# A change to a kernel

A Trainium2 kernel in Tile for eight cores. Each change is traced through the code before it is run; then its result is given, and at the end why.

## The inputs

From the reference program:

~~~python
D_MODEL = 2048
BATCH = 1
SEQ = 256
DEPTH = 2
N_META = 16
ATTN_HEADS = 16
ATTN_HEAD_DIM = 64
ATTN_WIDTH = ATTN_HEADS * ATTN_HEAD_DIM
Q_BLOCK = 128
CONV_WIDTH = D_MODEL - ATTN_WIDTH
CONV_K = 3
PROJ_WIDTH = 3 * ATTN_WIDTH + ATTN_HEADS + 3 * CONV_WIDTH
S5_GROUP = 16
S5_GROUPS = D_MODEL // S5_GROUP
S5_STATE = 64
S5_MIN_DECAY = 1e-4
S5_DT_MIN = 1e-3
S5_DT_MAX = 1e-1
FFN_HIDDEN = int(math.ceil(8 * D_MODEL / 3 / 256) * 256)
NORM_EPS = 1e-6
N_EVEN = (DEPTH + 1) // 2
N_ODD = DEPTH // 2
kernel_name = "fox_shortconv_s5_hybrid_trunk"
~~~

The reference program's inputs, by name, type and shape, before any split over the cores:

~~~text
x: bfloat16 [1, 256, 2048]
meta_tokens: bfloat16 [16, 2048]
norm_g: bfloat16 [2, 4, 2048]
ab_w_in: bfloat16 [1, 2048, 6160]
ab_b_f: bfloat16 [1, 16]
ab_conv_w: bfloat16 [1, 3, 1024]
ab_conv_b: bfloat16 [1, 1024]
ab_w_o: bfloat16 [1, 2048, 2048]
s5_a_re: bfloat16 [1, 128, 64]
s5_a_im: bfloat16 [1, 128, 64]
s5_log_step: bfloat16 [1, 128]
s5_b_re: bfloat16 [1, 128, 64, 16]
s5_b_im: bfloat16 [1, 128, 64, 16]
s5_c_re: bfloat16 [1, 128, 16, 64]
s5_c_im: bfloat16 [1, 128, 16, 64]
s5_d: bfloat16 [1, 2048]
s5_w_glu1: bfloat16 [1, 2048, 2048]
s5_w_glu2: bfloat16 [1, 2048, 2048]
ffn_w_gate: bfloat16 [2, 2048, 5632]
ffn_w_up: bfloat16 [2, 2048, 5632]
ffn_w_down: bfloat16 [2, 5632, 2048]
~~~

## The kernel

This version passes the check below. Parts that the changes do not touch are left out, as marked.

~~~python
import numpy as np
from concourse import mybir, bass
from concourse.masks import make_identity
AF = mybir.ActivationFunctionType
ALU = mybir.AluOpType
AX = mybir.AxisListType
BF = mybir.dt.bfloat16
F32 = mybir.dt.float32
AXES = ("core_a", "core_b", "hbm")
L = 272
LR = 256
NCH = 34
LNEXP = "natural_log_exp_and_others"
EPS = 1e-6
def input_shard_spec():
    ax = AXES
    return {
# ... lines 18 to 28 left out
        "s5_d": (None, ax),
        "s5_w_glu1": (None, None, ax),
        "s5_w_glu2": (None, None, ax),
        "ffn_w_gate": (None, None, ax),
        "ffn_w_up": (None, None, ax),
# ... lines 34 to 52 stand in the diff
    GROUP = [list(range(8))]
    out = outs[0]
    def tt(eng, o, a, b, op):
        return eng.tensor_tensor(out=o, in0=a, in1=b, op=op)
    def mul(eng, o, a, b):
        return tt(eng, o, a, b, ALU.mult)
    def add(eng, o, a, b):
        return tt(eng, o, a, b, ALU.add)
    def sub(eng, o, a, b):
        return tt(eng, o, a, b, ALU.subtract)
    def ts(eng, o, a, s1, op0, s2=None, op1=None):
        if op1 is None:
            return eng.tensor_scalar(out=o, in0=a, scalar1=s1, scalar2=None, op0=op0)
        return eng.tensor_scalar(out=o, in0=a, scalar1=s1, scalar2=s2, op0=op0, op1=op1)
    def stt(o, a, s, b, op0, op1):
        return V.scalar_tensor_tensor(out=o, in0=a, scalar=s, in1=b, op0=op0, op1=op1)
    def act(o, a, f, **kw):
        return S.activation(out=o, in_=a, func=f, **kw)
    import contextlib
    stack = contextlib.ExitStack()
    with stack:
        cp = stack.enter_context(tc.sbuf_pool(name="const", bufs=1))
        wp = stack.enter_context(tc.sbuf_pool(name="wts", bufs=1))
# ... lines 76 to 83 stand in the diff
            return ap_.tile(shape or [128, L], dt, name=name, tag="f1", bufs=14)
        def hb(name, shape=None, dt=BF):
            return ap_.tile(shape or [128, L], dt, name=name, tag="hb", bufs=8)
        def c1(name, shape, dt=F32):
            return ap_.tile(shape, dt, name=name, tag="c1", bufs=6)
        pp = stack.enter_context(tc.psum_pool(name="ps", bufs=1))
        def acc(name, dt=F32):
# ... lines 91 to 119 stand in the diff
        colb = {"q": 0, "k": 1024, "v": 2048, "gc": 3072 + 16 + 1024, "xc": 3072 + 16 + 2048, "gb": 3072 + 16}
        slot = {"q": (0, 0), "k": (0, 1), "v": (1, 0), "gc": (1, 1), "xc": (2, 0), "gb": (2, 1)}
        def load_in(n):
# ... lines 123 to 141 stand in the diff
        SY.dma_start(out=s5ab[8:16, :], in_=ins["s5_a_im"][0].rearrange("(q r) p -> q (r p)", r=2))
        lsb = cp.tile([128, 8], BF, name="lsb")
        lsv = ins["s5_log_step"].rearrange("o (q r) -> r o q", r=2)
        for r in range(2):
            SY.dma_start(out=lsb[64 * r:64 * r + 64, :], in_=lsv[r].broadcast_to([64, 8]))
        bw = cp.tile([128, 2, 8, 16], BF, name="bw")
        for ri, n in enumerate(("s5_b_re", "s5_b_im")):
            bv = ins[n][0].rearrange("(q r) p h -> r p q h", r=2)
            for r in range(2):
                SY.dma_start(out=bw[64 * r:64 * r + 64, ri], in_=bv[r])
        cw_in = cp.tile([128, 2, 2, 64], BF, name="cw_in")
        for ri, n in enumerate(("s5_c_re", "s5_c_im")):
            SY.dma_start(out=cw_in[:, ri], in_=ins[n][0].rearrange("(t g) h p -> (g h) t p", t=2))
# ... lines 155 to 180 stand in the diff
        invd = cp.tile([8, 128], F32, name="invd")
        V.memset(invd[:], 1.0 / 2048.0)
        onesb = cp.tile([128, 1], BF, name="onesb")
        V.memset(onesb[:], 1.0)
# ... lines 185 to 188 left out
        epsc = cp.tile([128, 1], F32, name="epsc")
        V.memset(epsc[:], EPS)
        ones1 = f1("ones1", [2, L])
        V.memset(ones1[:], 1.0)
        hpi = cp.tile([128, 1], F32, name="hpi")
        V.memset(hpi[:], float(np.pi / 2))
# ... lines 195 to 241 stand in the diff
        ts(V, zf[:], zf[:], bfc[:], ALU.add)
        az = f1("az", [2, L])
        act(az[:], zf[:], AF.Abs)
        act(az[:], az[:], AF.Exp, scale=-1.0)
        act(az[:], az[:], AF.Ln, bias=1.0)
        mnz = f1("mnz", [2, L])
        ts(V, mnz[:], zf[:], 0.0, ALU.min)
# ... lines 249 to 312 stand in the diff
        stt(cv[:], zc[:, 2:L + 2], cwf[:, 2:3], cv[:], ALU.mult, ALU.add)
        mul(V, cv[:], cv[:], r0b[:])
# ... lines 315 to 328 stand in the diff
        agS = [ap_.tile([24, L], F32, name=f"agS{i}") for i in range(5)]
# ... lines 330 to 339 stand in the diff
            st = pp.tile([1, 512], F32, name=name, tag="ms", bufs=2)
            for i, s in enumerate(srcs):
                T.matmul(st[0:1, 0:n], lhsT=onesb[:], rhs=s, start=(i == 0), stop=(i == len(srcs) - 1))
            sb = f1("stsb", [1, L])
            V.tensor_copy(out=sb[0:1, 0:n], in_=st[0:1, 0:n])
            return sb
        def bcast_sum(ag, n, name):
            ps = pp.tile([128, 512], F32, name=name, tag="ms", bufs=2)
            T.matmul(ps[:, 0:n], lhsT=invd[:], rhs=ag[0:8, 0:n], start=True, stop=True)
            return ps
        def ag_send(cc, dst, src, sem, pat, **sizes):
            return cc.remote_dma_broadcast_einops(dst, src, remote_sem=sem, repeat=pat, sizes=sizes or None)
        def mixer_out(cc, sems, mps, n, base, agm, agsA, agsB, gi, base_u, hown, pre, extra=None):
# ... lines 353 to 358 left out
            i0 = ag_send(cc, agm[:, :, 0, 0:n], mgg[:, 0, 0:n], sems[0], "R p f -> S p R f")
            sb = colsum([msq[:, t, 0:n] for t in range(2)], n, pre + "cs")
            i1 = ag_send(cc, agsA[0:8, 0:n], sb[0:1, 0:n], sems[1], "R p f -> S (R p) f")
            i2 = ag_send(cc, agm[:, :, 1, 0:n], mgg[:, 1, 0:n], sems[2], "R p f -> S p R f")
            for t in range(2):
                act(mg[:, t, 0:n], mps[t], AF.Copy, scale=Go[:, 4 * gi + 1, t:t + 1])
            if extra:
# ... lines 366 to 383 stand in the diff
            add(V, h1[:, :, 0:n], h1[:, :, 0:n], hown)
            hsq = f1(pre + "hsq", [128, 2, L], BF)
            act(hsq[:, :, 0:n], h1[:, :, 0:n], AF.Square)
            sb2 = colsum([hsq[:, t, 0:n] for t in range(2)], n, pre + "cs2")
            i3 = ag_send(cc, agsB[0:8, 0:n], sb2[0:1, 0:n], sems[3], "R p f -> S (R p) f")
            cc.wait_inc(sems[3], i3, acquire=[agsB[0:8, 0:n]])
            rp2 = bcast_sum(agsB, n, pre + "rp2")
            shh = f1(pre + "shh")
            V.tensor_copy(out=shh[:, 0:n], in_=rp2[:, 0:n])
            r2 = rstd_from(rp2[:, 0:n], n, "r2")
            return u2, h1, r2, shh
        KORD = [2 * r + t for t in range(2) for r in range(8)]
        def ffn_hidden(cc, sems, u2, r2, n, wgu, agH, pre, extra=None):
            incs = []
            S.preload_act_table_set("silu_and_others")
            def mm(ps, c0, k):
                T.matmul(ps[:, 0:n], lhsT=wgu[:, k, c0:c0 + 128], rhs=u2[:, k, 0:n], start=(k == 0), stop=(k == 15))
            def finish(t, gp, up):
                if t < 5:
                    m, ga, ua, rr = 128, gp[:, 0:n], up[:, 0:n], r2[:, 0:n]
                else:
                    m, ga, ua, rr = 64, gp[0:64, 0:n], gp[64:128, 0:n], r2[64:128, 0:n]
                g1 = f1("g1")
                u1 = f1("u1")
                mul(V, g1[:m, 0:n], ga, r2[:m, 0:n])
                act(g1[:m, 0:n], g1[:m, 0:n], AF.Silu)
                mul(V, u1[:m, 0:n], ua, rr)
                hd = hb("hd")
                mul(V, hd[:m, 0:n], g1[:m, 0:n], u1[:m, 0:n])
                if t < 5:
                    dst = agH[:, 8 * t:8 * t + 8, 0:n]
                    incs.append((ag_send(cc, dst, hd[:, 0:n], sems[t], "R p f -> S p R f"), dst))
                else:
                    dst = agH[:, 40:44, 0:n]
                    incs.append((ag_send(cc, dst, hd[:64, 0:n], sems[t], "R (a p) f -> S (R p) a f", a=4), dst))
            head = [(acc(pre + "g"), acc(pre + "u")) for _ in range(2)]
            for k in KORD:
                for t in range(2):
                    mm(head[t][0], 128 * t, k)
                    mm(head[t][1], 768 + 128 * t, k)
            for t in range(2):
                finish(t, *head[t])
            if extra:
                extra()
            for t in range(2, 6):
                gp = acc(pre + "g")
                up = acc(pre + "u") if t < 5 else None
                for k in KORD:
                    mm(gp, 128 * t, k)
                if t < 5:
# ... lines 434 to 443 stand in the diff
            ab = cp.tile([128, 2, 8], F32, name="ab")
            V.tensor_copy(out=ab[:].rearrange("p a b -> p (a b)"), in_=abp[:, 0:16])
            lam = t("lam")
            ts(V, lam[:], ab[:, 0], -1e-4, ALU.min)
            dl = t("dl")
            act(dl[:], lsb[:], AF.Exp)
            x1, ang = t("x1"), t("ang")
            mul(V, x1[:], lam[:], dl[:])
            mul(V, ang[:], ab[:, 1], dl[:])
            em, po, mk = t("em"), t("po"), t("mk")
            act(em[:], x1[:], AF.Exp)
            ts(V, em[:], em[:], -1.0, ALU.add)
            xs = t("xs")
            ts(V, xs[:], x1[:], -0.4, ALU.max)
            ts(V, po[:], xs[:], 1.0 / 8, ALU.mult, 1.0, ALU.add)
            for d in (7, 6, 5, 4, 3, 2):
                mul(V, po[:], po[:], xs[:])
                ts(V, po[:], po[:], 1.0 / d, ALU.mult, 1.0, ALU.add)
            mul(V, po[:], po[:], xs[:])
            ts(V, mk[:], x1[:], -0.35, ALU.is_ge)
            sub(V, po[:], po[:], em[:])
            mul(V, po[:], po[:], mk[:])
            add(V, em[:], em[:], po[:])
            mag = t("mag")
            ts(V, mag[:], em[:], 1.0, ALU.add)
            kq = t("kq")
            rg = t("rg")
            MAGIC = 12582912.0
            ts(V, kq[:], ang[:], float(1.0 / (2 * np.pi)), ALU.mult)
            ts(V, kq[:], kq[:], MAGIC, ALU.add)
            ts(V, kq[:], kq[:], -MAGIC, ALU.add)
            p1, p2 = 6.28125, 0.0019350051879882812
            p3 = float(2 * np.pi - p1 - p2)
            for c in (p1, p2, p3):
# ... lines 478 to 490 stand in the diff
            nr, ni = t("nr"), t("ni")
            mul(V, nr[:], em[:], cs[:])
            add(V, nr[:], nr[:], cm1[:])
            mul(V, ni[:], mag[:], sn[:])
            den, t1 = t("den"), t("t1")
            mul(V, den[:], lam[:], lam[:])
            mul(V, t1[:], ab[:, 1], ab[:, 1])
# ... lines 498 to 508 left out
            bb = cp.tile([128, 2, 8, 16], F32, name="bb")
# ... lines 510 to 518 left out
            pw = cp.tile([128, 2, 9, 8], F32, name="pw")
# ... lines 520 to 548 left out
            RT = cp.tile([128, 2, 8, NCH], F32, name="RT")
# ... lines 550 to 560 left out
            MD = cp.tile([128, 2, 8, 33], F32, name="MD")
            V.tensor_copy(out=MD[:], in_=m8[:].unsqueeze(1).unsqueeze(3).to_broadcast([128, 2, 8, 33]))
            V.memset(MD[:, :, :, 0:1], 0.0)
            CT = cp.tile([128, 2, 8, 16], F32, name="CT")
            cps = msc("cps", BF)
            for ri in range(2):
                for tt_ in range(2):
                    T.transpose(cps[0:64, (ri * 2 + tt_) * 128:(ri * 2 + tt_ + 1) * 128], cw_in[:, ri, tt_, :], identb[:])
            cpv = cps[0:64, 0:512].rearrange("p (a q r h) -> p a q r h", a=2, q=8, r=2)
            for r in range(2):
# ... lines 571 to 580 stand in the diff
                return a[:, r, 4 * h:4 * h + 4].unsqueeze(1).to_broadcast([128, n, 4, 16])
            E = V
            bbp = cp.tile([128, 2, 8, 32], BF, name="bbp")
            for r in range(2):
                ts(E, bbp[:, :, :, 16 * r:16 * r + 16], bb[:], padm[:, r:r + 1], ALU.mult)
            for src, n, dst in ((bb, 8, WT), (CT, 9, GD)):
                for ri in range(2):
                    for h in range(2):
# ... lines 589 to 593 left out
                        if dst is WT:
                            wa, wb = [a[:, 0:n].rearrange("p n q h -> p (n q) h").unsqueeze(2).to_broadcast([128, 32, 2, 16]) for a in (ta, tb2)]
                            tt(E, WT[:, ri, h].rearrange("p n q r h -> p (n q) r h"), wa, wb, ALU.add if ri else ALU.subtract)
                        elif ri == 0:
# ... lines 598 to 607 stand in the diff
                    for dh in range(2):
                        wps = msc("wps", BF)
# ... lines 610 to 615 stand in the diff
                for qq in range(4):
                    q = tt_ * 4 + qq
                    for ri in range(2):
                        T.matmul(kps[32 * qq:32 * qq + 32, 0:128], lhsT=bbp[:, ri, q, :], rhs=GD[:, ri, 0:8, q, :],
                                 start=(ri == 0), stop=(ri == 1), tile_position=(0, 32 * qq))
                kv = kps[:, 0:128].rearrange("p (d h) -> p d h", d=8).unsqueeze(2).to_broadcast([128, 8, 8, 16])
                mv = maskg.unsqueeze(1).unsqueeze(3).to_broadcast([128, 8, 8, 16])
                mul(V, KB[:, tt_], kv, mv)
                k0 = KB[:, tt_, 0].rearrange("p a b -> p (a b)")
# ... lines 625 to 658 stand in the diff
                gv = ins[n][0].rearrange("(k p) c -> p k c", p=128)
                for h in range(2):
# ... lines 661 to 666 stand in the diff
                ts(V, fg[:, t, :], fp[t][:, 0:L], Go[:, 3, t:t + 1], ALU.mult)
                act(fsq[0][:, t, :], fp[t][:, 0:L], AF.Square)
                mul(V, fsq[1][:, t, :], fg[:, t, :], h1[:, t, :])
                act(fsq[2][:, t, :], fp[t][:, 0:L], AF.Square, scale=Go[:, 3, t:t + 1])
            st3 = pp.tile([3, 512], F32, name="st3", tag="ms", bufs=2)
# ... lines 672 to 679 left out
            cc.wait_inc(sm_[6], i3, acquire=[agS[2][:]])
# ... lines 681 to 691 left out
            r5b = r5[:].unsqueeze(1).to_broadcast([128, 2, L])
            mul(V, h2[:], fg[:], r5b)
            add(V, h2[:], h2[:], h1[:])
            u6 = f1("u6", [128, 2, L], BF)
            for t in range(2):
                stt(u6[:, t, :], h2[:, t, :], Go[:, 4, t:t + 1], r6[:], ALU.mult, ALU.mult)
# ... lines 698 to 706 stand in the diff
        u6v = u6[:].rearrange("p t (c j) -> p t c j", j=8)
        spq = [acc(f"sq{i}") for i in range(4)]
        spv = [a[:, 0:136].rearrange("p (r t c) -> p r t c", r=2, t=2) for a in spq]
        for t_ in range(2):
# ... lines 711 to 732 left out
        V.tensor_tensor_scan(out=fl(zz[:]), data0=fl(MD[:]), data1=fl(vv[:]), initial=0.0, op0=ALU.mult, op1=ALU.add)
# ... lines 734 to 740 left out
        for q in range(8):
            t_, qq = q // 4, q % 4
            for j in range(8):
                for ri in range(2):
                    T.matmul(ypv[t_][32 * qq:32 * qq + 32, :, j], lhsT=CW[:, ri, j, q, :], rhs=xs_[:, ri, q, :],
                             start=False, stop=(q % 4 == 3 and j == 7 and ri == 1), tile_position=(0, 32 * qq), skip_group_check=True)
        gl = f1("gl", [128, 2, LR], BF)
        for t in range(2):
            act(gl[:, t, :], yp[t][:, 16:L], AF.Gelu_apprx_tanh)
# ... lines 750 to 770 stand in the diff
        agH1 = hp.tile([128, 44, LR], BF, name="agH1", offset=0)
        with tc.collective(replica_groups=GROUP, shared_outs=[agH1[:]], sems=6) as cc:
            sm_ = cc.sems
            ffn_hidden(cc, sm_, u4, r4, LR, wgu1, agH1, "f1")
            h3b = f1("h3b", [128, 2, LR], BF)
            V.tensor_copy(out=h3b[:], in_=h3[:, :, 0:LR])
# ... lines 777 to 788 left out
        with tc.collective(replica_groups=GROUP, shared_outs=[agA[:], agR[:], agF[:]], sems=3) as cc:
            sm_ = cc.sems
            i0 = ag_send(cc, agX, h3t[:], sm_[0], "R p t f -> S p t R f")
# ... lines 792 to 797 left out
            i1 = ag_send(cc, agF[:], ssf[:], sm_[1], "R p t -> S p R t")
            i2 = ag_send(cc, agO, fo[:], sm_[2], "R p t f -> S p t R f")
            cc.wait_inc(sm_[0], i0, acquire=[agR[:]])
            cc.wait_inc(sm_[1], i1, acquire=[agF[:]])
            cc.wait_inc(sm_[2], i2, acquire=[agA[:]])
            rsF = cp.tile([128, 2], F32, name="rsF")
            V.tensor_reduce(out=rsF[:], in_=agF[:].rearrange("p r t -> p t r"), axis=AX.X, op=ALU.add)
# ... lines 805 to 811 stand in the diff
                    SY.dma_start(out=out[0, 128 * t:128 * t + 128, 1024 * h:1024 * h + 1024], in_=ob[:, 1024 * h:1024 * h + 1024])
~~~

## The check

Each version is built for the chip and then run in the instruction-level simulator with its race detector on. The run must end, and the outputs must be finite and agree with the reference within bounds. A version can fail by a data race, a semaphore race, a deadlock, NaN or inf, wrong values, a read of memory that it has not written, or a refusal by the build. The simulator fills memory that was never written with NaN and refuses most reads of bytes that still belong to an earlier tile. Tile gives a tile its slot at its first write; tiles of one tag take their slots in the order in which the code first writes them, while other ready work may be reordered; a deadlock over slots is found when the kernel is built.

## Change 1, to the kernel above

~~~diff
--- before.py
+++ after.py
@@ -34,19 +34,18 @@
         "ffn_w_down": (None, None, ax),
     }
 def _consts():
-    c = np.zeros((128, 128 + 128 + 8 + 2 + 384 + 128), np.float32)
+    c = np.zeros((128, 128 + 8 + 2 + 128), np.float32)
     p = np.arange(128)
-    c[:, 0:128] = np.eye(128)
-    c[:, 128:256] = np.where(p[None, :] <= p[:, None], 0.0, -1e30)
+    c[:, 0:128] = np.where(p[None, :] <= p[:, None], 0.0, -1e30)
     for g in range(8):
-        c[:, 256 + g] = (p // 16 == g)
+        c[:, 128 + g] = (p // 16 == g)
     for a in range(2):
-        c[:, 264 + a] = (p // 64 == a)
-    c[:, 650:778] = ((p[:, None] % 32) // 16 == p[None, :] // 64)
+        c[:, 136 + a] = (p // 64 == a)
+    c[:, 138:266] = ((p[:, None] % 32) // 16 == p[None, :] // 64)
+    e = np.zeros((24, 3, 128), np.float32)
     for i in range(3):
-        for r in range(8):
-            c[r * 3 + i, 266 + i * 128: 266 + (i + 1) * 128] = 1.0 / 2048.0
-    return c
+        e[i::3, i] = 1.0 / 2048.0
+    return c, e
 def kernel(tc, ins, outs):
     nc = tc.nc
     V, S, P, T, SY = nc.vector, nc.scalar, nc.gpsimd, nc.tensor, nc.sync
@@ -76,8 +75,8 @@
         dp = stack.enter_context(tc.sbuf_pool(name="wdp", bufs=1))
         hp = stack.enter_context(tc.sbuf_pool(name="hp", bufs=1))
         ap_ = stack.enter_context(tc.sbuf_pool(name="acts", bufs=1))
-        def big(name, shape, dt=BF):
-            return ap_.tile(shape, dt, name=name, tag="big", bufs=4)
+        def big(tag, name, shape, dt=BF):
+            return ap_.tile(shape, dt, name=name, tag="big" + tag, bufs=1)
         def f2(name, shape=None, dt=F32):
             return ap_.tile(shape or [128, 2, L], dt, name=name, tag="f2", bufs=5)
         def f1(name, shape=None, dt=F32):
@@ -91,29 +90,29 @@
             return pp.tile([128, 512], dt, name=name, tag="acc", bufs=6)
         def msc(name, dt=F32):
             return pp.tile([128, 512 if dt == F32 else 1024], dt, name=name, tag="ms", bufs=2)
-        stack.enter_context(tc.manual_schedule(engines={mybir.EngineType.Activation}))
+        stack.enter_context(tc.manual_schedule())
         pid = nc.partition_id()
-        x01 = big("x01", [128, 2, 2048])
-        xT = big("xT", [128, 16, L])
-        u0 = big("u0", [128, 16, L])
-        xj = big("xj", [128, 2, 2048])
+        x01 = big("A", "x01", [128, 2, 2048])
+        xT = big("D", "xT", [128, 16, L])
+        u0 = big("C", "u0", [128, 16, L])
+        xj = big("B", "xj", [128, 2, 2048])
         xt = [x01[:, 0, :], x01[:, 1, :], xj[:, 0, :]]
         junk = xj[:, 1, :]
         x = ins["x"][0]
         glt = cp.tile([128, 128], BF, name="glt")
+        SY.dma_start(out=xt[2][0:16, :], in_=x[240:256, :])
         SY.dma_start(out=xt[0][0:16, :], in_=ins["meta_tokens"][:, :])
         SY.dma_start(out=xt[0][16:128, :], in_=x[0:112, :])
+        SY.dma_start(out=glt[:], in_=ins["norm_g"].rearrange("l n (k p) -> (l n k) p", p=128))
         SY.dma_start(out=xt[1][:, :], in_=x[112:240, :])
-        SY.dma_start(out=xt[2][0:16, :], in_=x[240:256, :])
-        SY.dma_start(out=glt[:], in_=ins["norm_g"].rearrange("l n (k p) -> (l n k) p", p=128))
-        carr = _consts()
+        carr, earr = _consts()
         ctab = nc.inline_tensor(carr)
+        etab = nc.inline_tensor(earr)
         cst = cp.tile([128, carr.shape[1]], F32, name="cst")
-        identf = cst[:, 0:128]
-        maskg = cst[:, 256:264]
-        padm = cst[:, 264:266]
-        maskw = cst[:, 650:778]
-        selst = cst[0:24, 266:650].rearrange("p (i m) -> p i m", i=3)
+        selst = cp.tile([24, 3, 128], F32, name="selst")
+        maskg = cst[:, 128:136]
+        padm = cst[:, 136:138]
+        maskw = cst[:, 138:266]
         wi = ins["ab_w_in"][0].rearrange("(k p) c -> p k c", p=128)
         wfg = cp.tile([128, 16, 2], BF, name="wfg")
         w8 = [dp.tile([128, 16, 256], BF, name=f"win{i}", offset=8192 * i) for i in range(3)]
@@ -123,19 +122,20 @@
             i, h = slot[n]
             SY.dma_start(out=w8[i][:, :, h * 128:(h + 1) * 128], in_=wi[:, :, bass.ds(pid * 128 + colb[n], 128)])
         load_in("q")
+        load_in("k")
         SY.dma_start(out=wfg[:], in_=wi[:, :, bass.ds(pid * 2 + 3072, 2)])
-        SY.dma_start(out=cst[:], in_=ctab[:, :])
         bfc = cp.tile([2, 1], BF, name="bfc")
         SY.dma_start(out=bfc[:], in_=ins["ab_b_f"].rearrange("o h -> h o"))
-        for n in ("k", "v", "gc", "xc"):
+        SY.dma_start(out=cst[:], in_=ctab[:, :])
+        for n in ("v", "gc", "xc"):
             load_in(n)
         cwc = cp.tile([128, 4], BF, name="cwc")
         SY.dma_start(out=cwc[:, 0:3], in_=ins["ab_conv_w"][0].rearrange("j c -> c j"))
         SY.dma_start(out=cwc[:, 3:4], in_=ins["ab_conv_b"].rearrange("o c -> c o"))
         load_in("gb")
-        wo = big("wo", [128, 16, 256])
+        wo = big("A", "wo", [128, 16, 256])
         wov = ins["ab_w_o"][0].rearrange("(k p) c -> p k c", p=128)
-        for h in (1, 0):
+        for h in (0, 1):
             SY.dma_start(out=wo[:, 8 * h:8 * h + 8], in_=wov[:, 8 * h:8 * h + 8])
         s5ab = cp.tile([16, 128], BF, name="s5ab")
         SY.dma_start(out=s5ab[0:8, :], in_=ins["s5_a_re"][0].rearrange("(q r) p -> q (r p)", r=2))
@@ -155,26 +155,31 @@
         dcol = cp.tile([128, 2], BF, name="dcol")
         SY.dma_start(out=dcol[:], in_=ins["s5_d"][0].rearrange("(t p) -> p t", p=128))
         g13b = cp.tile([128, 256], BF, name="g13b")
-        SY.dma_start(out=g13b[:], in_=ins["norm_g"][1, 3:4, bass.ds(pid * 256, 256)].broadcast_to([128, 256]))
         def load_ffn(l):
             wgu = wp.tile([128, 16, 1408], BF, name=f"wgu{l}", tag="wgu")
             gv = ins["ffn_w_gate"][l].rearrange("(k p) c -> p k c", p=128)
             uv = ins["ffn_w_up"][l].rearrange("(k p) c -> p k c", p=128)
-            for k in range(0, 16, 4):
-                SY.dma_start(out=wgu[:, k:k + 4, 0:704], in_=gv[:, k:k + 4, :])
-                SY.dma_start(out=wgu[:, k:k + 4, 768:1408], in_=uv[:, k:k + 4, 0:640])
+            for c0, c1_ in ((0, 256), (256, 512), (512, 704)):
+                for k in range(0, 16, 8):
+                    SY.dma_start(out=wgu[:, k:k + 8, c0:c1_], in_=gv[:, k:k + 8, c0:c1_])
+                    ce = min(c1_, 640)
+                    SY.dma_start(out=wgu[:, k:k + 8, 768 + c0:768 + ce], in_=uv[:, k:k + 8, c0:ce])
             SY.dma_start(out=wgu[:, :, 704:768], in_=uv[:, :, 640:704])
             wd = dp.tile([128, 44, 256], BF, name=f"wd{l}", offset=0)
             dv = ins["ffn_w_down"][l].rearrange("(r c) n -> c r n", r=8)
             for t in range(5):
-                SY.dma_start(out=wd[:, 8 * t:8 * t + 8, :], in_=dv[128 * t:128 * t + 128])
+                for r in (0, 4):
+                    SY.dma_start(out=wd[:, 8 * t + r:8 * t + r + 4, :], in_=dv[128 * t:128 * t + 128, r:r + 4])
             for r in range(8):
                 SY.dma_start(out=wd[16 * r:16 * r + 16, 40:44, :],
                              in_=ins["ffn_w_down"][l, 704 * r + 640:704 * r + 704].rearrange("(a p) n -> p a n", a=4))
             return wgu, wd
         wgu0, wd0 = load_ffn(0)
+        SY.dma_start(out=selst[:], in_=etab[:, :, :])
         identb = cp.tile([128, 128], BF, name="identb")
         make_identity(nc, identb[:])
+        identf = cp.tile([128, 128], F32, name="identf")
+        P.tensor_copy(out=identf[:], in_=identb[:])
         onesf = cp.tile([128, 128], F32, name="onesf")
         V.memset(onesf[:], 1.0)
         maskb = cp.tile([128, 128], BF, name="maskb")
@@ -195,47 +200,58 @@
         S.preload_act_table_set(LNEXP)
         ssx = cp.tile([128, 3], F32, name="ssx")
         V.memset(ssx[:], 1.0)
+        act(junk[:16], xt[2][:16], AF.Square, accum_out=ssx[:16, 2:3])
         act(junk[:], xt[0][:], AF.Square, accum_out=ssx[:, 0:1])
+        act(junk[:], xt[1][:], AF.Square, accum_out=ssx[:, 1:2])
+        rcx = cp.tile([128, 3], F32, name="rcx")
+        act(rcx[:], ssx[:], AF.Ln, scale=1.0 / 2048.0, bias=epsc[:])
+        act(rcx[:], rcx[:], AF.Exp, scale=-0.5)
         G = cp.tile([128, 8, 16], F32, name="G")
         Go = cp.tile([128, 8, 2], F32, name="Go")
+        gps = msc("gps", BF)
+        T.transpose(gps[:, 0:128], glt[:], identb[:])
+        V.tensor_copy(out=G[:].rearrange("p a b -> p (a b)"), in_=gps[:, 0:128])
+        xg2 = big("B", "xg2", [128, 16, L])
         for kk in range(0, 16, 2):
             tp = pp.tile([128, 2, L], BF, name="tp", tag="acc", bufs=6)
             for j in range(2):
                 k = kk + j
                 for i, n in ((0, 128), (1, 128), (2, 16)):
                     T.transpose(tp[:, j, i * 128:i * 128 + n], xt[i][:n, k * 128:(k + 1) * 128], identb[:n, :n])
-            if kk == 0:
-                gps = msc("gps", BF)
-                T.transpose(gps[:, 0:128], glt[:], identb[:])
-                V.tensor_copy(out=G[:].rearrange("p a b -> p (a b)"), in_=gps[:, 0:128])
-            if (kk // 2) % 2 == 0:
-                V.tensor_copy(out=xT[:, kk:kk + 2, :], in_=tp[:])
-            else:
-                S.copy(out=xT[:, kk:kk + 2, :], in_=tp[:])
-            for k in (kk, kk + 1):
-                ts(V, u0[:, k, :], xT[:, k, :], G[:, 0, k:k + 1], ALU.mult)
-        V.tensor_copy(out=Go[:], in_=G[:, :, bass.ds(pid * 2, 2)])
-        act(junk[:], xt[1][:], AF.Square, accum_out=ssx[:, 1:2])
-        act(junk[:16], xt[2][:16], AF.Square, accum_out=ssx[:16, 2:3])
-        rcx = cp.tile([128, 3], F32, name="rcx")
-        act(rcx[:], ssx[:], AF.Ln, scale=1.0 / 2048.0, bias=epsc[:])
-        act(rcx[:], rcx[:], AF.Exp, scale=-0.5)
-        r0p = msc("r0p")
-        for i, n in ((0, 128), (1, 128), (2, 16)):
-            dg = f1("dg", [128, 128])
-            ts(V, dg[:n, :n], cst[:n, 0:n], rcx[:n, i:i + 1], ALU.mult)
-            T.matmul(r0p[:, i * 128:i * 128 + n], lhsT=onesf[:n, :], rhs=dg[:n, :n], start=True, stop=True)
-        r0b = f1("r0b")
-        V.tensor_copy(out=r0b[:], in_=r0p[:, 0:L])
-        V.tensor_copy(out=maskb[:], in_=cst[:, 128:256])
-        sel = cp.tile([2, 2, 128], F32, name="sel")
-        for h in range(2):
-            V.tensor_copy(out=sel[:, h, :], in_=cst[0:2, h:h + 1].to_broadcast([2, 128]))
+            for j in range(2):
+                ts(V, u0[:, kk + j, :], tp[:, j, :], G[:, 0, kk + j:kk + j + 1], ALU.mult)
+            S.copy(out=xT[:, kk:kk + 2, :], in_=tp[:])
         def proj(w, c0, m, name):
             ps = acc(name)
             for k in range(16):
                 T.matmul(ps[:m, 0:L], lhsT=w[:, k, c0:c0 + m], rhs=u0[:, k, :], start=(k == 0), stop=(k == 15))
             return ps
+        def wsl(n):
+            i, h = slot[n]
+            return w8[i], h * 128
+        qT = hb("qT")
+        kT = hb("kT")
+        vT = hb("vT")
+        qps = proj(*wsl("q"), 128, "qps")
+        r0p = msc("r0p")
+        for i, n in ((0, 128), (1, 128), (2, 16)):
+            dg = f1("dg", [128, 128])
+            ts(V, dg[:n, :n], identf[:n, 0:n], rcx[:n, i:i + 1], ALU.mult)
+            T.matmul(r0p[:, i * 128:i * 128 + n], lhsT=onesf[:n, :], rhs=dg[:n, :n], start=True, stop=True)
+        r0b = f1("r0b")
+        V.tensor_copy(out=r0b[:], in_=r0p[:, 0:L])
+        stt(qT[:], qps[:, 0:L], 0.125, r0b[:], ALU.mult, ALU.mult)
+        V.tensor_copy(out=Go[:], in_=G[:, :, bass.ds(pid * 2, 2)])
+        r0s = f1("r0s")
+        mul(P, r0s[:], r0b[:], r0b[:])
+        for k in range(16):
+            ts(P, xg2[:, k, :], xT[:, k, :], G[:, 2, k:k + 1], ALU.mult)
+        ps = proj(*wsl("k"), 128, "kps")
+        mul(V, kT[:], ps[:, 0:L], r0b[:])
+        V.tensor_copy(out=maskb[:], in_=cst[:, 0:128])
+        sel = cp.tile([2, 2, 128], F32, name="sel")
+        for h in range(2):
+            V.tensor_copy(out=sel[:, h, :], in_=identf[0:2, h:h + 1].to_broadcast([2, 128]))
         fps = proj(wfg, 0, 2, "fps")
         zf = f1("zf", [2, L])
         mul(V, zf[:], fps[0:2, 0:L], r0b[0:2, :])
@@ -249,64 +265,83 @@
         sub(V, mnz[:], az[:], mnz[:])
         negc = f1("negc", [2, L])
         V.tensor_tensor_scan(out=negc[:], data0=ones1[:], data1=mnz[:], initial=0.0, op0=ALU.mult, op1=ALU.add)
-        def wsl(n):
-            i, h = slot[n]
-            return w8[i], h * 128
-        qT = hb("qT")
-        kT = hb("kT")
-        vT = hb("vT")
-        ps = proj(*wsl("q"), 128, "qps")
-        stt(qT[:], ps[:, 0:L], 0.125, r0b[:], ALU.mult, ALU.mult)
-        ps = proj(*wsl("k"), 128, "kps")
-        mul(V, kT[:], ps[:, 0:L], r0b[:])
-        ps = proj(*wsl("v"), 128, "vps")
-        mul(V, vT[:], ps[:, 0:L], r0b[:])
+        xown = f1("xown", [128, 2, L], BF)
+        gg = cp.tile([128, 2, 2], F32, name="gg")
+        mul(V, gg[:, 0, :], Go[:, 1, :], Go[:, 2, :])
+        mul(V, gg[:, 1, :], Go[:, 5, :], Go[:, 6, :])
+        QT = ((0, 128), (128, 128), (256, 16))
+        sps = [acc("sps0"), acc("sps1"), acc("sps2a"), acc("sps2b")]
+        def sview(qt, hh):
+            q0, qn = QT[qt]
+            kn = q0 + qn
+            return sps[2 + hh][:qn, 0:kn] if qt == 2 else sps[qt][:qn, hh * kn:(hh + 1) * kn]
+        for qt, (q0, qn) in enumerate(QT):
+            kn = q0 + qn
+            for hh in range(2):
+                b0 = 64 * hh
+                sv = sview(qt, hh)
+                T.matmul(sv, lhsT=qT[b0:b0 + 64, q0:kn], rhs=kT[b0:b0 + 64, 0:kn], start=True, stop=False)
+                T.matmul(sv, lhsT=sel[:, hh, 0:qn], rhs=negc[:, 0:kn], start=False, stop=False)
+                T.matmul(sv[:, q0:kn], lhsT=identb[:qn, :qn], rhs=maskb[:qn, :qn], start=False, stop=True)
+        vps = proj(*wsl("v"), 128, "vps")
+        pes = []
+        for qt, (q0, qn) in enumerate(QT):
+            kn = q0 + qn
+            nm = c1("nm", [128, 2])
+            sm = c1("sm", [128, 2])
+            pe = ap_.tile([128, 2, L], BF, name=f"pe{qt}", tag="f1", bufs=14)
+            if qt < 2:
+                V.tensor_reduce(out=nm[:qn], in_=sps[qt][:qn, 0:2 * kn].rearrange("p (h k) -> p h k", h=2), axis=AX.X, op=ALU.max, negate=True)
+            else:
+                for hh in range(2):
+                    V.tensor_reduce(out=nm[:qn, hh:hh + 1], in_=sview(2, hh), axis=AX.X, op=ALU.max, negate=True)
+            for hh in range(2):
+                act(pe[:qn, hh, :kn], sview(qt, hh), AF.Exp, bias=nm[:qn, hh:hh + 1], accum_out=sm[:qn, hh:hh + 1])
+            pes.append((pe, sm))
+        mul(V, vT[:], vps[:, 0:L], r0b[:])
         vtp = msc("vtp", BF)
         for i, n in ((0, 128), (1, 128), (2, 16)):
             T.transpose(vtp[:n, i * 128:(i + 1) * 128], vT[:, i * 128:i * 128 + n], identb[:])
         vtok = ap_.tile([128, 3, 128], BF, name="vtok")
-        V.tensor_copy(out=vtok[:, 0:2, :].rearrange("p a b -> p (a b)"), in_=vtp[:, 0:256])
-        V.tensor_copy(out=vtok[0:16, 2, :], in_=vtp[0:16, 256:384])
-        QT = ((0, 128), (128, 128), (256, 16))
+        S.copy(out=vtok[:, 0:2, :].rearrange("p a b -> p (a b)"), in_=vtp[:, 0:256])
+        S.copy(out=vtok[0:16, 2, :], in_=vtp[0:16, 256:384])
+        for pe, sm in pes:
+            qn = QT[pes.index((pe, sm))][1]
+            kn = sum(QT[pes.index((pe, sm))])
+            V.reciprocal(out=sm[:qn], in_=sm[:qn])
+            for hh in range(2):
+                ts(V, pe[:qn, hh, :kn], pe[:qn, hh, :kn], sm[:qn, hh:hh + 1], ALU.mult)
+        pT = ap_.tile([128, 2, 3, L], BF, name="pT", tag="GD", bufs=1)
+        for qt, (q0, qn) in enumerate(QT):
+            kn = q0 + qn
+            pe = pes[qt][0]
+            tps = msc("tps", BF)
+            tv = tps[:, 0:2 * (qt + 1) * qn].rearrange("p (h b q) -> p h b q", h=2, b=qt + 1)
+            for hh in range(2):
+                for kb in range(qt + 1):
+                    kbn = min(128, kn - kb * 128)
+                    T.transpose(tv[:kbn, hh, kb, :], pe[:qn, hh, kb * 128:kb * 128 + kbn], identb[:qn, :qn])
+            nb = min(qt + 1, 2)
+            V.tensor_copy(out=pT[:, :, 0:nb, q0:kn], in_=tv[:, :, 0:nb, :])
+            if qt == 2:
+                V.tensor_copy(out=pT[:16, :, 2, q0:kn], in_=tv[:16, :, 2, :])
         oT = hb("oT")
+        ops = acc("ops")
         for hh in range(2):
             b0 = 64 * hh
-            pT = f2(f"pT{hh}", [128, 3, L], BF)
-            for qt, (q0, qn) in enumerate(QT):
-                kn = q0 + qn
-                sps = acc("sps")
-                T.matmul(sps[:qn, :kn], lhsT=qT[b0:b0 + 64, q0:kn], rhs=kT[b0:b0 + 64, 0:kn], start=True, stop=False)
-                T.matmul(sps[:qn, :kn], lhsT=sel[:, hh, 0:qn], rhs=negc[:, 0:kn], start=False, stop=False)
-                T.matmul(sps[:qn, q0:kn], lhsT=identb[:qn, :qn], rhs=maskb[:qn, :qn], start=False, stop=True)
-                nm = c1("nm", [128, 1])
-                V.tensor_reduce(out=nm[:qn], in_=sps[:qn, :kn], axis=AX.X, op=ALU.max, negate=True)
-                pe = hb("pe")
-                sm = c1("sm", [128, 1])
-                act(pe[:qn, :kn], sps[:qn, :kn], AF.Exp, bias=nm[:qn], accum_out=sm[:qn])
-                V.reciprocal(out=sm[:qn], in_=sm[:qn])
-                ts(V, pe[:qn, :kn], pe[:qn, :kn], sm[:qn], ALU.mult)
-                tps = msc("tps", BF)
-                for kb in range(qt + 1):
-                    kbn = min(128, kn - kb * 128)
-                    T.transpose(tps[:kbn, kb * 128:kb * 128 + qn], pe[:qn, kb * 128:kb * 128 + kbn], identb[:qn, :qn])
-                for kb in range(qt + 1):
-                    kbn = min(128, kn - kb * 128)
-                    V.tensor_copy(out=pT[:kbn, kb, q0:kn], in_=tps[:kbn, kb * 128:kb * 128 + qn])
-            ops = acc("ops")
             for kb, (k0, kbn) in enumerate(QT):
-                T.matmul(ops[b0:b0 + 64, k0:L], lhsT=vtok[:kbn, kb, b0:b0 + 64], rhs=pT[:kbn, kb, k0:L],
-                         start=(kb == 0), stop=(kb == 2))
-            V.tensor_copy(out=oT[b0:b0 + 64, :], in_=ops[b0:b0 + 64, 0:L])
+                T.matmul(ops[b0:b0 + 64, k0:L], lhsT=vtok[:kbn, kb, b0:b0 + 64], rhs=pT[:kbn, hh, kb, k0:L],
+                         start=(kb == 0), stop=(kb == 2), skip_group_check=True)
         gcs = f1("gcs")
         zc = f1("zc", [128, L + 2])
-        V.memset(zc[:, 0:2], 0.0)
+        P.memset(zc[:, 0:2], 0.0)
+        cwf = cp.tile([128, 4], F32, name="cwf")
+        P.tensor_copy(out=cwf[:], in_=cwc[:])
         ps = proj(*wsl("gc"), 128, "gcps")
-        mul(V, gcs[:], ps[:, 0:L], r0b[:])
-        mul(V, gcs[:], gcs[:], r0b[:])
+        V.tensor_copy(out=oT[:], in_=ops[:, 0:L])
+        mul(V, gcs[:], ps[:, 0:L], r0s[:])
         ps = proj(*wsl("xc"), 128, "xcps")
         mul(V, zc[:, 2:], ps[:, 0:L], gcs[:])
-        cwf = cp.tile([128, 4], F32, name="cwf")
-        V.tensor_copy(out=cwf[:], in_=cwc[:])
         cv = f1("cv")
         ts(V, cv[:], zc[:, 0:L], cwf[:, 0:1], ALU.mult, cwf[:, 3:4], ALU.add)
         stt(cv[:], zc[:, 1:L + 1], cwf[:, 1:2], cv[:], ALU.mult, ALU.add)
@@ -315,14 +350,6 @@
         ps = proj(*wsl("gb"), 128, "gbps")
         cT = hb("cT")
         mul(V, cT[:], ps[:, 0:L], cv[:])
-        xg2 = big("xg2", [128, 16, L])
-        for k in range(16):
-            ts(V, xg2[:, k, :], xT[:, k, :], G[:, 2, k:k + 1], ALU.mult)
-        xown = f1("xown", [128, 2, L], BF)
-        V.tensor_copy(out=xown[:], in_=xT[:, bass.ds(pid * 2, 2), :])
-        gg = cp.tile([128, 2, 2], F32, name="gg")
-        mul(V, gg[:, 0, :], Go[:, 1, :], Go[:, 2, :])
-        mul(V, gg[:, 1, :], Go[:, 5, :], Go[:, 6, :])
         agA = ap_.tile([128, 16, L], BF, name="agA")
         agM = ap_.tile([128, 8, 2, L], BF, name="agM")
         agH0 = hp.tile([128, 44, L], BF, name="agH0", offset=0)
@@ -330,10 +357,12 @@
         agF = ap_.tile([128, 8, 2], F32, name="agF")
         def fl3(a):
             return a.rearrange("p a b c -> p a (b c)")
-        def rstd_from(ps_ap, n, name, dt=F32):
+        def rstd_from(ps_ap, n, name, hcopy=None):
             r = f1(name)
             ln = f1("ln")
             act(ln[:, 0:n], ps_ap, AF.Ln, bias=epsc[:])
+            if hcopy is not None:
+                act(hcopy[:, 0:n], ln[:, 0:n], AF.Exp, scale=-0.5)
             act(r[:, 0:n], ln[:, 0:n], AF.Exp, scale=-0.5)
             return r
         def colsum(srcs, n, name):
@@ -366,18 +395,16 @@
                 extra()
             cc.wait_inc(sems[1], i1, acquire=[agsA[0:8, 0:n]])
             rp = bcast_sum(agsA, n, pre + "rp")
-            r1 = rstd_from(rp[:, 0:n], n, "r1")
             r1h = hb(pre + "r1h")
-            V.tensor_copy(out=r1h[:, 0:n], in_=r1[:, 0:n])
+            r1 = rstd_from(rp[:, 0:n], n, "r1", r1h)
             cc.wait_inc(sems[0], i0, acquire=[agm[:, :, 0, 0:n]])
             cc.wait_inc(sems[2], i2, acquire=[agm[:, :, 1, 0:n]])
-            u2 = big(pre + "u2", [128, 16, L])
+            u2 = big("C" if gi == 0 else "D", pre + "u2", [128, 16, L])
             u2v = u2[:, :, 0:n].rearrange("p (r t) f -> p r t f", t=2)
-            for t in range(2):
-                for r in range(0, 8, 4):
-                    rb = r1h[:, 0:n].unsqueeze(1).to_broadcast([128, 4, n])
-                    mul(V, u2v[:, r:r + 4, t, :], agm[:, r:r + 4, t, 0:n], rb)
-                    add(V, u2v[:, r:r + 4, t, :], u2v[:, r:r + 4, t, :], base_u(r, t))
+            for t, ra, re in ((0, 0, 2), (0, 2, 5), (0, 5, 8), (1, 0, 4), (1, 4, 8)):
+                rb = r1h[:, 0:n].unsqueeze(1).to_broadcast([128, re - ra, n])
+                mul(V, u2v[:, ra:re, t, :], agm[:, ra:re, t, 0:n], rb)
+                add(V, u2v[:, ra:re, t, :], u2v[:, ra:re, t, :], base_u(ra, re, t))
             h1 = f2(pre + "h1")
             rb = r1[:, 0:n].unsqueeze(1).to_broadcast([128, 2, n])
             mul(V, h1[:, :, 0:n], mg[:, :, 0:n], rb)
@@ -434,10 +461,12 @@
                     for k in KORD:
                         mm(up, 768 + 128 * t, k)
                 finish(t, gp, up)
+                if extra:
+                    extra()
             S.preload_act_table_set(LNEXP)
             for t, (i, d) in enumerate(incs):
                 cc.wait_inc(sems[t], i, acquire=[d])
-        def s5_small_a():
+        def s5_small():
             t = lambda n: cp.tile([128, 8], F32, name=n)
             abp = msc("abp", BF)
             T.transpose(abp[:, 0:16], s5ab[:], identb[0:16, 0:16])
@@ -478,13 +507,13 @@
                 ts(V, rg[:], kq[:], -c, ALU.mult)
                 add(V, ang[:], ang[:], rg[:])
             ts(V, ang[:], ang[:], 3.1415925, ALU.min, -3.1415925, ALU.max)
-            return t, ab, lam, em, mag, ang
-        def s5_small_b(t, ab, lam, em, mag, ang):
             sn, cs, sh = t("sn"), t("cs"), t("sh")
+            S.preload_act_table_set("silu_and_others")
             act(sn[:], ang[:], AF.Sin)
             act(sh[:], ang[:], AF.Sin, scale=0.5)
             act(cs[:], ang[:], AF.Abs)
             act(cs[:], cs[:], AF.Sin, scale=-1.0, bias=hpi[:])
+            S.preload_act_table_set(LNEXP)
             cm1 = t("cm1")
             mul(V, cm1[:], sh[:], sh[:])
             ts(V, cm1[:], cm1[:], -2.0, ALU.mult)
@@ -571,10 +600,9 @@
                 for ri in range(2):
                     V.tensor_copy(out=CT[64 * r:64 * r + 64, ri], in_=cpv[:, ri, :, r, :])
             return bb, pw, CT, RT, MD
-        def s5_big(bb, pw, CT):
-            WT = big("WT", [128, 2, 2, 8, 4, 2, 16])
-            CW = big("CW", [128, 2, 8, 8, 32])
-            GD = ap_.tile([128, 2, 9, 8, 16], BF, name="GD")
+        def s5_big(bb, pw, CT, res):
+            WT = big("D", "WT", [128, 2, 2, 8, 4, 2, 16])
+            GD = ap_.tile([128, 2, 9, 8, 16], BF, name="GD", tag="GD", bufs=1)
             def pwh(r, n, h):
                 return pw[:, r, 0:n, 4 * h:4 * h + 4].unsqueeze(3).to_broadcast([128, n, 4, 16])
             def vh(a, r, n, h):
@@ -598,10 +626,13 @@
                             sub(E, dst[:, ri, :, hs, :], ta[:, 0:n], tb2[:, 0:n])
                         else:
                             stt(fl3(dst[:, ri, :, hs, :]), fl3(ta[:, 0:n]), -1.0, fl3(tb2[:, 0:n]), ALU.mult, ALU.subtract)
+                        yield
+            CW = big("A", "CW", [128, 2, 8, 8, 32])
             for ri in range(2):
                 for r in range(2):
                     ts(E, CW[:, ri, :, :, 16 * r:16 * r + 16], GD[:, ri, 1:9], padm[:, r:r + 1], ALU.mult)
-            WTT = big("WTT", [128, 2, 2, 8, 128])
+                yield
+            WTT = big("B", "WTT", [128, 2, 2, 8, 128])
             mw = maskw.unsqueeze(1).to_broadcast([128, 4, 128])
             for tt_ in range(2):
                 for ri in range(2):
@@ -610,6 +641,7 @@
                         for d in range(4):
                             T.transpose(wps[:, d * 128:(d + 1) * 128], WT[:, ri, tt_, 4 * dh + d].rearrange("p q r h -> p (q r h)"), identb[:])
                         mul(V, WTT[:, tt_, ri, 4 * dh:4 * dh + 4], wps[:, 0:512].rearrange("p (a b) -> p a b", a=4), mw)
+                        yield
             KB = ap_.tile([128, 2, 8, 8, 16], BF, name="KB")
             for tt_ in range(2):
                 kps = msc("kps2")
@@ -625,34 +657,45 @@
                 dcf = c1("dcf", [128, 1])
                 V.tensor_copy(out=dcf[:], in_=dcol[:, tt_:tt_ + 1])
                 stt(k0, identf, dcf[:], k0, ALU.mult, ALU.add)
-            return CW, WTT, KB
-        s5box = []
+                yield
+            res.extend((CW, WTT, KB))
         outsA = [agA[:], agM[:], agS[0][:], agS[1][:]]
         with tc.collective(replica_groups=GROUP, shared_outs=outsA, sems=6) as cc:
             sm_ = cc.sems
+            i1 = ag_send(cc, agA[:, 0:8, :], oT[:], sm_[1], "R p f -> S p R f")
             i0 = ag_send(cc, agA[:, 8:16, :], cT[:], sm_[0], "R p f -> S p R f")
-            i1 = ag_send(cc, agA[:, 0:8, :], oT[:], sm_[1], "R p f -> S p R f")
-            cc.wait_inc(sm_[0], i0, acquire=[agA[:, 8:16, :]])
+            bb, pw, CT, RT, MD = s5_small()
+            V.tensor_copy(out=xown[:], in_=xT[:, bass.ds(pid * 2, 2), :])
+            s5res = []
+            gen = s5_big(bb, pw, CT, s5res)
+            def step(n=1):
+                for _ in range(n):
+                    next(gen, None)
             cc.wait_inc(sm_[1], i1, acquire=[agA[:, 0:8, :]])
             mp = [acc(f"mp{t}") for t in range(2)]
-            for j, k in enumerate(list(range(8, 16)) + list(range(8))):
+            for k in range(8):
                 for t in range(2):
-                    T.matmul(mp[t][:, 0:L], lhsT=wo[:, k, 128 * t:128 * t + 128], rhs=agA[:, k, :], start=(j == 0), stop=(j == 15))
-            def base0(r, t):
-                return xg2[:].rearrange("p (r t) f -> p r t f", t=2)[:, r:r + 4, t, :]
+                    T.matmul(mp[t][:, 0:L], lhsT=wo[:, k, 128 * t:128 * t + 128], rhs=agA[:, k, :], start=(k == 0), stop=False)
+            cc.wait_inc(sm_[0], i0, acquire=[agA[:, 8:16, :]])
+            for t in range(2):
+                for k in range(8, 16):
+                    T.matmul(mp[t][:, 0:L], lhsT=wo[:, k, 128 * t:128 * t + 128], rhs=agA[:, k, :], start=False, stop=(k == 15))
+            def base0(ra, re, t):
+                return xg2[:].rearrange("p (r t) f -> p r t f", t=2)[:, ra:re, t, :]
             u2, h1, r2, shh = mixer_out(cc, sm_[2:6], [mp[t][:, 0:L] for t in range(2)], L, None, agM, agS[0], agS[1], 0, base0, xown[:], "a",
-                                    lambda: s5box.append(s5_small_a()))
+                                    lambda: step(2))
         with tc.collective(replica_groups=GROUP, shared_outs=[agH0[:], agS[2][:]], sems=7) as cc:
             sm_ = cc.sems
-            def tables():
-                bb, pw, CT, RT, MD = s5_small_b(*s5box[0])
-                s5box.append((RT, MD) + tuple(s5_big(bb, pw, CT)))
-            ffn_hidden(cc, sm_[0:6], u2, r2, L, wgu0, agH0, "f0", tables)
-            RT, MD, CW, WTT, KB = s5box[1]
+            ffn_hidden(cc, sm_[0:6], u2, r2, L, wgu0, agH0, "f0", step)
             fp = [acc(f"fp{t}") for t in range(2)]
             for k in range(44):
                 for t in range(2):
                     T.matmul(fp[t][:, 0:L], lhsT=wd0[:, k, 128 * t:128 * t + 128], rhs=agH0[:, k, :], start=(k == 0), stop=(k == 43))
+                if k % 3 == 2:
+                    step()
+            for _ in gen:
+                pass
+            CW, WTT, KB = s5res
             glu = []
             for n in ("s5_w_glu1", "s5_w_glu2"):
                 w = hp.tile([128, 16, 256], BF, name=n, offset=8192 * len(glu))
@@ -661,6 +704,7 @@
                     SY.dma_start(out=w[:, 8 * h:8 * h + 8], in_=gv[:, 8 * h:8 * h + 8])
                 glu.append(w)
             wgu1, wd1 = load_ffn(1)
+            SY.dma_start(out=g13b[:], in_=ins["norm_g"][1, 3:4, bass.ds(pid * 256, 256)].broadcast_to([128, 256]))
             fg = f2("fg")
             fsq = [f1(f"fsq{i}", [128, 2, L], BF) for i in range(3)]
             for t in range(2):
@@ -698,9 +742,9 @@
             h2g = f1("h2g", [128, 2, LR], BF)
             for t in range(2):
                 ts(V, h2g[:, t, :], h2[:, t, 16:], Go[:, 6, t:t + 1], ALU.mult)
-        agR = big("agR", [128, 8, 2, LR])
+        agR = big("C", "agR", [128, 8, 2, LR])
         outsB = [agR[:], agA[:], agM[:], agS[3][:], agS[4][:]]
-        cc_ctx = tc.collective(replica_groups=GROUP, shared_outs=outsB, sems=6)
+        cc_ctx = tc.collective(replica_groups=GROUP, shared_outs=outsB, sems=7)
         cc = cc_ctx.__enter__()
         i4 = ag_send(cc, agR[:], h2g[:], cc.sems[5], "R p t f -> S p R t f")
         S.preload_act_table_set("gelu_apprx_tanh_and_others")
@@ -750,21 +794,27 @@
         S.preload_act_table_set(LNEXP)
         agG = agA[:, :, 0:LR].rearrange("p (r t) f -> p r t f", t=2)
         sm_ = cc.sems
-        i0 = ag_send(cc, agG, gl[:], sm_[0], "R p t f -> S p R t f")
-        cc.wait_inc(sm_[0], i0, acquire=[agA[:]])
+        i0 = ag_send(cc, agG[:, :, 0, :], gl[:, 0, :], sm_[0], "R p f -> S p R f")
+        i5 = ag_send(cc, agG[:, :, 1, :], gl[:, 1, :], sm_[6], "R p f -> S p R f")
+        cc.wait_inc(sm_[0], i0, acquire=[agG[:, :, 0, :]])
         zp = [[acc(f"zp{w}{t}") for t in range(2)] for w in range(2)]
         m1 = f2("m1", [128, 2, LR])
+        for k in KORD[:8]:
+            for t in range(2):
+                for w in range(2):
+                    T.matmul(zp[w][t][:, 0:LR], lhsT=glu[w][:, k, 128 * t:128 * t + 128], rhs=agA[:, k, 0:LR], start=(k == 0), stop=False)
+        cc.wait_inc(sm_[6], i5, acquire=[agG[:, :, 1, :]])
         for t in range(2):
             for w in (1, 0):
-                for k in range(16):
-                    T.matmul(zp[w][t][:, 0:LR], lhsT=glu[w][:, k, 128 * t:128 * t + 128], rhs=agA[:, k, 0:LR], start=(k == 0), stop=(k == 15))
+                for k in KORD[8:]:
+                    T.matmul(zp[w][t][:, 0:LR], lhsT=glu[w][:, k, 128 * t:128 * t + 128], rhs=agA[:, k, 0:LR], start=False, stop=(k == 15))
             sg = f1("sg", [128, LR])
             act(sg[:], zp[1][t][:, 0:LR], AF.Exp, scale=-1.0)
             ts(V, sg[:], sg[:], 1.0, ALU.add)
             V.reciprocal(out=sg[:], in_=sg[:])
             mul(V, m1[:, t, :], zp[0][t][:, 0:LR], sg[:])
-        def base1(r, t):
-            return agR[:, r:r + 4, t, :]
+        def base1(ra, re, t):
+            return agR[:, ra:re, t, :]
         cc.wait_inc(sm_[5], i4, acquire=[agR[:]])
         u4, h3, r4, _ = mixer_out(cc, sm_[1:5], [m1[:, t, :] for t in range(2)], LR, None, agM, agS[3], agS[4], 1, base1, h2[:, :, 16:], "b")
         cc_ctx.__exit__(None, None, None)
@@ -805,7 +855,7 @@
             act(rsF[:], rsF[:], AF.Ln, scale=1.0 / 2048.0, bias=epsc[:])
             act(rsF[:], rsF[:], AF.Exp, scale=-0.5)
             for t in range(2):
-                ob = big(f"ob{t}", [128, 2048])
+                ob = big("AB"[t], f"ob{t}", [128, 2048])
                 for h in range(2):
                     stt(ob[:, 1024 * h:1024 * h + 1024].rearrange("p (r f) -> p r f", r=4), agO[:, t, 4 * h:4 * h + 4, :], rsF[:, t:t + 1],
                         agX[:, t, 4 * h:4 * h + 4, :], ALU.mult, ALU.add)
~~~

### Trace

1. Hunks, in order.
 - `_consts` shrinks `cst` to 266 columns and moves the selectors to a second table `e`.
 - `big` gets four tags A–D with one slot each.
 - `manual_schedule()` now covers every engine; input loads are reordered.
 - `load_ffn` is cut differently; `selst` and `identf` become tiles; the `g13b` load moves.
 - `u0` and `xT` are both taken from `tp` in PSUM; `xg2` is built on gpsimd.
 - Attention works on both heads together (`sps`, `pe`, `pT`, `ops`).
 - `rstd_from` gains `hcopy`; the `u2` loop is re-split.
 - `s5_small` is merged and `s5_big` becomes a generator.
 - Mixer 0 and the GLU matmuls wait for half-gathers; sems go from 6 to 7.

2. Constants. 128+8+2+128 = 266; masks start at 0, 128, 136 and 138, and the views use the same offsets. `e[i::3, i]` fills rows 3r+i, as the old loop did. Bytes: old `cst` 778*4 = 3112; new 1064 + 1536 + 512 = 3112. The four big slots hold at most 8192, 8704, 8704 and 8704, where they had 4*8704. No space is added.

3. Does each tag-A–D chain end one tile before the next begins, in program order?
 - A: `x01`, `wo`, `CW`, `ob0`. `CW` is first written after eight yields; `step(2)` gives two in mixer 0, after all `wo` matmuls, and the rest come later.
 - B: `xj`, `xg2`, `WTT`, `ob1`. `xg2` is written by gpsimd after the `xt[2]` transposes and squares. `WTT` needs ten yields, past the last `base0` read.
 - C: `u0`, `au2`, `agR`. `u0` ends at the `gb` projection.
 - D: `xT`, `WT`, `bu2`. The last `xT` read is `V.tensor_copy(out=xown[:], in_=xT[...])`, printed before the first `step`.
 Every chain is ordered, though in the code `wo` is first written before the squares and transposes of `x01` and has to wait for them.

4. In-order queues: can one block itself? SY reaches `wo` after all x loads and waits for squares and transposes of `x01`, which need `identb` (gpsimd), those loads and, for the slots of `tp`, also `G` from `glt`, loaded earlier on SY. `maskb` needs `cst`, loaded ahead of `wo`. `wd0` at offset 0 waits for the projections, whose last weight load `gb` is earlier on SY; `selst` follows and is not needed by them. T: `gps` needs `glt`, then `tp`; V copies `G` before the `u0` products. No wait points back along its own queue.

5. PSUM tag `acc`, six slots: tp0–tp7 take 0–5, 0, 1; `qps` 2, `kps` 3, `fps` 4, `sps0` 5, `sps1` 0, `sps2a` 1, `sps2b` 2, `vps` 3, `ops` 4, `gcps` 5, `xcps` 0, `gbps` 1. `sps2b` waits for `stt(qT...)`, `vps` for `kT`, `ops` for `zf`, `gcps` for the exps of `sps0`. Each of those precedes, on its own engine, anything that needs the later tile. For `c1`, nm and sm three times fill exactly six slots.

6. Two engines on one bank: V reads `tp` for `u0`, S reads it for `xT`. The Trainium skill's PSUM page says even read with read in one bank and quadrant collides. Both are accesses to one tile, and Tile serializes same-bank pairs of two engines, so the pair is ordered.

7. Scores in one bank. qt=0: head 0 in columns 0–127, head 1 in 128–255; qt=1: 0–255 and 256–511, a full bank; qt=2: 272 columns each in separate banks. Head 1's `start=True` clears bits but not data, and head 0's group has ended by then. Row tiles: head 0 ends with `identb` at K=128, spanning all rows before head 1's rows 64–127; the K=16 case has its own banks. Within head 1 the K=64 matmul at row 64 is followed by `sel` at K=2, row 0, in the same bank. The old loop issued the same pair into one bank; nothing here makes it denser, but the risk stays.

8. Is every `pT` byte that is read written? qt=0 writes block 0, columns 0–127; qt=1 blocks 0–1, columns 128–255; qt=2 blocks 0–1, columns 256–271, plus 16 partitions of block 2. Reads take block kb from column k0 with 128, 128, 16 partitions: all covered. `tv` needs 128, 512 and 96 columns. `vtok[0:16, 2]` is copied from written rows. `pT` is 3264 bytes under tag GD; `GD` needs 4608 and comes after `ops`. In `ops` the heads sit in different quadrants, so neither `start` touches the other's bits.

9. f1, 14 slots: ones1, three dg, r0b, r0s, zf, az, mnz, negc, three pe, zc make 14; `gcs` takes a freed dg or ones1 slot. `xown` is now first written later, with more tiles already free.

10. FFN loads: gate 0–704 in three pieces; up 0–256, 256–512, 512–640 to 768–1408; 704–768 separately. `wd` takes r 0–3 and 4–7. Complete.

11. Generator: yields 8 + 2 + 8 + 2 = 20; steps 2 + 5 + 14 = 21, then a drain loop, so `CW, WTT, KB = s5res` has three items. The allocation of `ta` and `tb2` is in left-out lines; their printed reads end before each yield. Transposes and `kps` between the `fp` matmuls go to ms banks, so `fp` sums keep their bits. Sin runs under the silu set, and LNEXP is reloaded after.

12. Semaphores: `i1` on sm_[1] covers agA 0–7 and `i0` on sm_[0] covers 8–15; each matmul half follows its own wait. In the last mixer `i0` uses 0, `mixer_out` 1–4, `i4` 5, `i5` 6: seven, one send each. KORD[:8] is 0,2,..,14, which is `agG[:, :, 0]`; KORD[8:] ends at 15, so `stop` fires on the last matmul.

13. New names: `stt(k0, identf, dcf[:], ...)` now gets the tile `identf`, formerly a slice. Would the builder refuse a tile without `[:]`? The printed lines do not settle it, so it remains a risk rather than a finding. `rstd_from` swaps `dt` for `hcopy`; the printed callers pass three arguments or `r1h`, while the callers for r5 and r6 are left out. `ln` feeds both exps before its slot is reused. The `u2` pieces 0–2, 2–5, 5–8 and 0–4, 4–8 cover all ranks.

14. Weighing: no certain fault appears. The riskiest new access is `WT` taking the slot of `xT` under full manual order; the `xown` copy placed before `step` closes it. Remaining doubts are the bare `identf` operand and left-out callers. The forecast is a pass.

Verdict before the run: it passes the check (chance of passing: 70 in 100).

### Result

The version failed with a data race.

~~~text
concourse.bass_interp.WorkerRaceCondition: Worker process crashed during simulation: 1 (exit code 1), 2 (exit code 1), 3 (exit code 1), 4 (exit code 1), 5 (exit code 1), 6 (exit code 1), 7 (exit code 1), 8 (exit code 1)
Worker 1 raised bass_rust.PsumBankConflict: PSUM bank conflict (core 0): PE WRITE(sps0_433) and the earlier PE WRITE(sps0_433) both use PSUM bank 3, partitions 0-31, and nothing orders them: the earlier instruction is PE instruction #199 and engine PE is only synchronized with PE instructions through #197. PSUM collision: two Tensor Engine matmuls from different row tiles (stationary operands at SBUF partitions 0 and 64, tiling mode 64x128) write the same PSUM bank quadrant (partitions 0-127 and 0-127) without ordering. The PE array runs different row tiles of one tiling mode concurrently; on  [cut]
Prior Instruction I-437 :  PE Matmult wait:S[Activation_88]>=11 out=[dt.float32@sps0_433_set:[[512, 128], [1, 128]]] in=[dt.bfloat16@kT_327_set:[[272, 64], [1, 128]], dt.bfloat16@qT_326_set:[[272, 64], [1, 128]]] start_tensor_calc=True stop_tensor_calc=False tile_size=(64, 128) tile_position=(0, 0) ldweights=False  layer=timed_kernel
Current Instruction I-440 :  PE Matmult out=[dt.float32@sps0_433_set+128:[[512, 128], [1, 128]]] in=[dt.bfloat16@kT_327_set+17408:[[272, 64], [1, 128]], dt.bfloat16@qT_326_set+17408:[[272, 64], [1, 128]]] start_tensor_calc=True stop_tensor_calc=False tile_size=(64, 128) tile_position=(64, 0) ldweights=False  layer=timed_kernel
Prior Instruction Traceback:
File "kernel.py", line 283, in kernel
T.matmul(sv, lhsT=qT[b0:b0 + 64, q0:kn], rhs=kT[b0:b0 + 64, 0:kn], start=True, stop=False)
~~~

## Trying a fix

The message names two score matmuls of qt=0 in bank 3. I-437 is head 0 at tile_position (0, 0); I-440 is head 1 at (64, 0), writing sps0 from column 128, with operands offset by 17408 = 64*272. Both use tile_size (64, 128). The change set this off with `sps[qt][:qn, hh * kn:(hh + 1) * kn]`: both heads share a bank. The `sel` and full-row `identb` matmuls between them supply no ordering that the checker accepts, and PE is synchronized only through #197, before the earlier write, #199. Disjoint columns do not help. `sps1` repeats the slip at qt=1. Head 0 and head 1 need different banks. Grouping qt=0 and qt=1 by head takes columns 0-127 and 128-383, so four tiles still suffice; the joint maximum must then be taken per head.

~~~diff
--- before.py
+++ after.py
@@ -275,5 +275,5 @@
             q0, qn = QT[qt]
             kn = q0 + qn
-            return sps[2 + hh][:qn, 0:kn] if qt == 2 else sps[qt][:qn, hh * kn:(hh + 1) * kn]
+            return sps[2 + hh][:qn, 0:kn] if qt == 2 else sps[hh][:qn, q0:q0 + kn]
         for qt, (q0, qn) in enumerate(QT):
             kn = q0 + qn
@@ -291,9 +291,6 @@
             sm = c1("sm", [128, 2])
             pe = ap_.tile([128, 2, L], BF, name=f"pe{qt}", tag="f1", bufs=14)
-            if qt < 2:
-                V.tensor_reduce(out=nm[:qn], in_=sps[qt][:qn, 0:2 * kn].rearrange("p (h k) -> p h k", h=2), axis=AX.X, op=ALU.max, negate=True)
-            else:
-                for hh in range(2):
-                    V.tensor_reduce(out=nm[:qn, hh:hh + 1], in_=sview(2, hh), axis=AX.X, op=ALU.max, negate=True)
+            for hh in range(2):
+                V.tensor_reduce(out=nm[:qn, hh:hh + 1], in_=sview(qt, hh), axis=AX.X, op=ALU.max, negate=True)
             for hh in range(2):
                 act(pe[:qn, hh, :kn], sview(qt, hh), AF.Exp, bias=nm[:qn, hh:hh + 1], accum_out=sm[:qn, hh:hh + 1])
~~~

Each score bank now sees only one head's 64-row tile. Columns end at 384 of 512, and qt=1's start clears bits of a finished group without clearing its data. Four acc tiles and the slot order remain, and every reader still precedes the later tile that needs its slot. No space is added. Hidden faults remain possible past this early stop, notably the bare `identf` operand and the left-out callers; the patch itself carries little risk. Chance of passing: 77 in 100.

The patched version passed the check.

The pass confirms that one bank per head ends the report; the patched version was not run on a chip. It cures the fault for the heads' score matmuls at qt=0 and qt=1. The `tensor_reduce` it replaces already took one maximum per head, in one instruction for both; what the attempt calls a joint maximum was no maximum across heads. The patch gives up that single instruction and the separate banks of qt=0 and qt=1: a head's qt=0 reads now also wait for its qt=1 matmuls. No other printed place needs the same mend.

## Why change 1 failed

The deciding rule is in the message and in the Trainium skill's PSUM page: two row tiles of one tiling mode must not write one bank and quadrant at the same time. Before the change, `sps = acc("sps")` inside both loops gave each head and query tile its own tile. Whether these two writes overlap on a chip across a K=128 matmul is unclear: the skill also says matmuls start and complete in program order.

The trace in hindsight. Step 7 reached the place and closed it wrongly: "head 0 ends with `identb` at K=128, spanning all rows before head 1's rows 64–127". It assumed that a full-height matmul in between orders two row tiles, which the checker does not accept. Its remark that nothing became denser holds for the pair it names, the QK matmul at row 64 and `sel`, but passes over the two heads' QK matmuls, which the change brought into one bank. `b0 = 64 * hh` beside a `sview` returning `sps[qt]` for both heads showed the loss. The pair that step 7 named remains in the patched version.

Step 8 miscounts `tv`: 2·(qt+1)·qn gives 256, 512 and 96 columns, not 128 first; all fit. Step 13's doubt about the bare `identf` is settled: the patched version keeps it and passes.

To carry over. When a change packs several matmul outputs into one PSUM bank, list the start partition of each stationary operand: two row tiles of one tiling mode that write the same quadrant need separate banks, or a wait or an explicit drain that orders them, and a full-height matmul printed between them is not to be taken as ordering.
